# A change to a kernel

A Trainium2 kernel in raw Bass. Each change is traced through the code before it is run; then its result is given, and at the end why.

## The inputs

From the reference program:

~~~python
D_MODEL = 1024
BATCH = 1
SEQ = 256
DEPTH = 1
PLE_DIM = 256
MIX_WIDTH = D_MODEL
GDN_WIDTH = MIX_WIDTH // 2
HGRN_WIDTH = MIX_WIDTH - GDN_WIDTH
HEAD_DIM = 128
GDN_HEADS = GDN_WIDTH // HEAD_DIM
HGRN_HEADS = HGRN_WIDTH // HEAD_DIM
CONV_WIDTH = 4
GDN_CHUNK = 64
HGRN_CHUNK = 16
D_FF = 4 * D_MODEL
EPS = 1e-6
OFF_GDN_QKV = 0
OFF_GDN_Z = OFF_GDN_QKV + 3 * GDN_WIDTH
OFF_GDN_A = OFF_GDN_Z + GDN_WIDTH
OFF_GDN_B = OFF_GDN_A + GDN_HEADS
OFF_HG_F = OFF_GDN_B + GDN_HEADS
OFF_HG_I = OFF_HG_F + HGRN_WIDTH
OFF_HG_Q = OFF_HG_I + HGRN_WIDTH
OFF_HG_G = OFF_HG_Q + HGRN_WIDTH
IN_COLS = OFF_HG_G + HGRN_WIDTH
N_META = 16
D_MIX = D_MODEL
D_SC = D_MIX // 2
D_CF = D_MIX - D_SC
N_GROUPS_SC = 8
N_GROUPS_CF = 8
SC_WIDTH = 3
CF_WIDTH = 31
D_IN = 3 * D_SC + 2 * D_CF
PEER_HEADS = 8
PEER_N_KEYS = 128
PEER_N_EXPERTS = PEER_N_KEYS * PEER_N_KEYS
PEER_D_KEY = 256
PEER_D_HALF = PEER_D_KEY // 2
PEER_TOPK = 16
PEER_CHUNK = 256
_drawn_inputs = setup_inputs
def setup_inputs(seed=0):
    out = dict(first_inputs(seed))
    for name, value in second_inputs(seed + 1).items():
        if name != "x":
            out[name + "_2"] = value
    return out
def setup_inputs(seed=0):
    import zlib
    import numpy as np
    out = dict(_drawn_inputs(seed))
    spreads = {}
    factors = {'gdn_a_log': 3.465,
     'gdn_dt_bias': 7.044,
     'gdn_norm': 3.982,
     'hgrn_norm': 3.323,
     'post_mix_norm': 2.894,
     'pre_mlp_norm': 3.158,
     'post_mlp_norm': 9.367,
     'ple_norm': 17.365,
     'norm_mix_g_2': 3.244,
     'cf_conv_b_2': 10.276,
     'cf_ln_g_2': 26.144,
     'cf_ln_b_2': 25.012,
     'out_norm_g_sc_2': 29.18,
     'out_norm_g_cf_2': 25.795,
     'norm_ffn_g_2': 19.804,
     'final_norm_g_2': 8.018}
    for name, (base, spread) in spreads.items():
        noise = np.random.default_rng([zlib.crc32(name.encode()), seed]).standard_normal(out[name].shape)
        drawn = base * np.exp(spread * noise) if base else spread * noise
        out[name] = __import__('jax').numpy.asarray(drawn.astype(out[name].dtype))
    for name, factor in factors.items():
        out[name] = (out[name] * factor).astype(out[name].dtype)
    return out
~~~

## The kernel

This version passes the check below. Parts that the changes do not touch are left out, as marked.

~~~python
from contextlib import ExitStack
import concourse.bass as bass
from concourse import mybir
F32 = mybir.dt.float32
U32 = mybir.dt.uint32
F32R = mybir.dt.float32r
BF16 = mybir.dt.bfloat16
ALU = mybir.AluOpType
ACT = mybir.ActivationFunctionType
AX_X = mybir.AxisListType.X
P = 128
D = 1024
T = 256
NT = T // P
KD = D // P
HALF = 512
NH = 4
NC = NH * NT
META = 16
FF = 4096
EPS = 1e-6
SC_TAPS, CF_TAPS, GDN_TAPS = 3, 31, 4
NHH = 16
TOPK = 16
PEER_H = 8
N_KEYS = 128
LEVELS = 7
BIG = 1e30
LOWEST = -3.4028235e38
R = 4
S = 2
TILES_FQ = 8
TILES_QKV = 12
TILES_ZI = 8
TILES_G = 4
TILES_OUT = 8
MLP_ROUNDS = FF // P // 8
G_QKV = TILES_FQ
G_ZI = G_QKV + TILES_QKV
G_G = G_ZI + TILES_ZI
G_OUT = G_G + TILES_G
G_MLP = G_OUT + TILES_OUT
G_PLE = G_MLP + MLP_ROUNDS * 16
G_GATE = G_PLE + 2
G_IN2 = G_GATE + 8
G_OUT2 = G_IN2 + 20
G_WQ = G_OUT2 + 8
G_KEYS = G_WQ + 16
G_PEER = G_KEYS + 2
G_END = G_PEER + 2 * N_KEYS
PAD = 2
PEER_BODY = 4
G_V = G_PEER + N_KEYS
U_TOP = NHH * NT
U_SUMS = U_TOP + (PEER_H + 1) * NT
U_PICKED = 76
assert G_PEER % R == 0 and G_MLP % R == 0 and G_END % R == 0 and PEER_BODY % R == 0
COLS = {}
_at = 0
for _name, _n in (("pre_mix", 8), ("head_norm", 2), ("pre_mlp", 8), ("mix2", 8), ("ffn2", 8),
                  ("gdn_conv", 12 * GDN_TAPS), ("sc_conv", 4 * SC_TAPS), ("cf_conv", 4 * CF_TAPS),
# ... lines 62 to 64 left out
NCOLS = _at
C_IDENT, C_ONES, C_TRI, C_LAST = 0, 128, 256, 384
C_MASK = 512
C_MASKT = C_MASK + LEVELS * P
C_BIAS = C_MASKT + LEVELS * P
C_BIAST = C_BIAS + P
C_IOTA = C_BIAST + P
C_IOTA16 = C_IOTA + P
C_NEGHALF = C_IOTA16 + 16
C_EPS = C_NEGHALF + 16
NCONST = C_EPS + 1
def two_stack_kernel(nc, x_in, pT_in, consts_in, cols_in, rows_in, small_in, wab_in, meta_in,
                     stream_in, out):
    ctx = ExitStack()
    with ctx:
        def sb(name, shape, dt=F32):
            return ctx.enter_context(nc.sbuf_tensor(name, shape, dt))
        def sem(name):
            return ctx.enter_context(nc.semaphore(name))
        ARENA = 32768
        arena_at = (nc.sbuf_base + 31) // 32 * 32
        arena = sb("arena", [P, ARENA])
        ring = sb("ring", [P, R, D])
        w_hi = sb("w_hi", [P, S, D], F32R)
        w_lo = sb("w_lo", [P, S, D], F32R)
# ... lines 90 to 95 left out
        idxT = sb("idxT", [P, 3, T])
        hot1, hot2 = (consts[:, at:at + 1024].rearrange("p (a n e) -> p a n e", a=2, n=4)
                      for at in (C_TRI, C_TRI + 1024))
# ... lines 99 to 101 left out
        bank = [ctx.enter_context(nc.psum_tensor(f"bank{b}", [P, HALF], F32)) for b in range(8)]
# ... lines 103 to 117 left out
        def split_area(name, *shape):
            n = 1
            for x in shape:
                n *= x
            both = []
            taken[0] = (taken[0] + 7) // 8 * 8
            for part in ("hi", "lo"):
                t = nc.alloc_sbuf_tensor_at(f"{name}_{part}", [P, *shape], F32R, offset=arena_at + 4 * taken[0])
                area(n)
                both.append(t)
            return both
# ... lines 129 to 187 left out
        act_all = arena[:, :].rearrange("p (e t) -> p e t", t=T)
        u_free = 84
# ... lines 190 to 205 left out
        ones = consts[:, C_ONES:C_ONES + P]
        iota = consts[:, C_IOTA:C_IOTA + P]
# ... lines 208 to 214 left out
        def block_scale(n, k):
            if n == 1:
                return col("head_norm", k // NH)
            return col(block_cols[n], k) if block_cols[n] else 1.0
        def conv_c(blk, c):
            return conv[:, blk + c // 2, (c % 2) * P:(c % 2 + 1) * P]
        def pair(buf, m):
            return buf[:, 2 * m:2 * m + 2, :].rearrange("p t n -> p (t n)")
        def cc(buf, c):
            return buf[:, c:c + 1]
        def quad(buf, b):
            return buf[:, 4 * b:4 * b + 4, :]
        def bank4(b):
            return bank[b][:, :].rearrange("p (c n) -> p c n", c=4)
        def over(a, n):
            return a.unsqueeze(1).to_broadcast([P, n, a.shape[-1]])
        def spread(a, n):
            return a.unsqueeze(2).to_broadcast([P, a.shape[-1], n])
        def col(name, i):
            return cols[:, COLS[name] + i:COLS[name] + i + 1]
# ... lines 235 to 256 left out
        rstd = [mstat[:, 84:86], mstat[:, 86:88]]
        mss = mstat[:, 88:92]
        zeros = sb("zeros", [P, P // 2])
        slot_full = [sem(f"slot_full{s}") for s in range(R)]
        hi_done = sem("hi_done")
        lo_done = sem("lo_done")
        hi_used = sem("hi_used")
        tiles_done = sem("tiles_done")
# ... lines 265 to 310 left out
        pk_full, pk_out, hot1_ready, hot2_ready, g_full, w_out = (
            sem("pk_full"), sem("pk_out"), sem("hot1_ready"), sem("hot2_ready"), sem("g_full"), sem("w_out"))
        gel_out, wgt_out, peer_full = sem("gel_out"), sem("wgt_out"), sem("peer_full")
        wab_split, pT_high, pT_split = sem("wab_split"), sem("pT_high"), sem("pT_split")
        mid_step, wgt_step = sem("mid_step"), sem("wgt_step")
        dist2_ready, square2_ready = sem("dist2_ready"), sem("square2_ready")
        yT_high, yT_ready, qT_high = sem("yT_high"), sem("yT_ready"), sem("qT_high")
        Y_AT = [5, 6, 7, 8, 1, 2, 3, 4]
        block = ctx.enter_context(nc.Block())
        @block.sync
        def _(sp_eng):
            for s in range(R):
                sp_eng.dma_start(ring[:, s, :], stream_in[s]).then_inc(slot_full[s], 16)
            with sp_eng.Fori(1, G_END // R) as i:
                for s in range(R):
                    sp_eng.wait_ge(lo_done, i * R + (s - R + 1))
                    sp_eng.dma_start(ring[:, s, :], stream_in[bass.ds(i * R + s, 1), :, :].rearrange("a p n -> p (a n)"))\
                          .then_inc(slot_full[s], 16)
            for s in range(PAD):
                sp_eng.wait_ge(lo_done, G_END + s - R + 1)
                sp_eng.dma_start(ring[:, s, :], stream_in[G_END + s]).then_inc(slot_full[s], 16)
            sp_eng.wait_ge(normed_done, 2 * 6 + 2)
            sp_eng.dma_start(out.rearrange("b (t p) d -> p (b t) d", p=P), normed).then_inc(out_done, 16)
            sp_eng.wait_ge(out_done, 16)
        @block.tensor
        def _(pe):
            def tile(g):
                pe.wait_ge(hi_done, g + 1)
                return g % S, g + 1
            def product(o, a, b, first, last):
                nc.tensor.matmul(o, a[0], b[0], start=first, stop=False)
                nc.tensor.matmul(o, a[0], b[1], start=False, stop=False)
                return nc.tensor.matmul(o, a[1], b[0], start=False, stop=last)
            def cut(parts, o):
                return parts[0][:, o], parts[1][:, o]
            def hT_cut(k, o):
                return hT_hi[:, k, o], hT_lo[:, k, o]
            def hT_block(n, k):
                pe.wait_ge(tr_lo, KD * n + k + 1)
            def transposes(n):
                src = transposed[n]
                def block(k, t):
                    o = (k % 2) * T + t * P
                    return nc.tensor.transpose(bank[k // 2][:, o:o + P], src[:, t, k * P:(k + 1) * P], ident)
                pe.wait_ge(normed_done, 2 * n + 1)
                for k in range(KD):
                    block(k, 0)
                pe.wait_ge(normed_done, 2 * n + 2)
                for b in range(4):
                    block(2 * b, 1)
                    block(2 * b + 1, 1).then_inc(tr_full, 1)
# ... lines 362 to 377 left out
            def out_block(w, o, cols_of, stage=None):
                blocks = iter(range(KD))
                passes(w, [(o, hT_cut(k, cols_of), slice(k * P, (k + 1) * P), True, k == 0, k == KD - 1)
                           for k in range(KD)],
                       None if stage is None else lambda: hT_block(stage, next(blocks)))
            def row_tile(w, lhs_of, b0, first, last):
                passes(w, [(bank[b0 + 2 * t + c][:, :], lhs_of(t), slice(c * HALF, (c + 1) * HALF), False, first, last)
                           for t in range(NT) for c in range(2)])
            def rows_out(g0, n, lhs, b0=0, stage=None):
                for k in range(n):
                    w = tile(g0 + k)
                    if stage is not None:
                        hT_block(stage, k)
                    row_tile(w, lambda t: lhs(k, t), b0, k == 0, k == n - 1)
            def hT_lhs(k, t):
                return hT_cut(k, slice(t * P, (t + 1) * P))
# ... lines 394 to 399 left out
            def free_a(m):
                if m < 4:
                    pe.wait_ge(meta_out, 1)
                elif m - 4 < 8:
                    pe.wait_ge(fq_out, m - 3)
                else:
                    pe.wait_ge(conv_out, m - 4 - 8 + 1)
# ... lines 407 to 512 left out
            def heads(b, lhs, rhs_of):
                for hd in range(NH):
                    mm = nc.tensor.matmul(bank[b][:, hd * P:(hd + 1) * P], lhs(hd), rhs_of(hd), start=True, stop=True)
                return mm
            def hcol(buf):
                return lambda hd: buf[:, hd * P:(hd + 1) * P]
# ... lines 519 to 534 left out
            def open_sums(opening):
                for b in range(4):
                    mm = nc.tensor.matmul(bank[b][:, :], zb, zb.unsqueeze(1).to_broadcast([P, HALF // P, P]),
                                          start=opening, stop=not opening)
                return mm
# ... lines 540 to 562 left out
            def taken_in2(j):
                if j < 8:
                    pe.wait_ge(gg_out if j % 2 == 0 else u_out, j // 2 + 1)
                else:
                    pe.wait_ge((cg_out, m_out, bg_out)[(j - 8) % 3], (j - 8) // 3 + 1)
# ... lines 568 to 575 left out
            def column_sums(b, operand):
                for k in range(NH):
                    mm = nc.tensor.matmul(bank[b][:, 0:T], ones, operand[:, k, :], start=(k == 0), stop=(k == NH - 1))
                return mm
# ... lines 580 to 590 left out
            for m in range(NHH):
# ... lines 592 to 594 left out
                out_block(w, bank[4 + m % 4][:, 0:T], slice(0, T), 5 if m == 0 else None)
            pe.wait_ge(qT_out, NHH)
            for n in range(2):
                slot, low = tile(G_KEYS + n)
                pe.wait_ge(lo_done, low)
                for t in range(NT):
                    for q in range(8):
# ... lines 602 to 607 left out
                high.then_inc(hi_used, 1)
                mm.then_inc(tiles_done, 1)
            pe.wait_ge(sc_out, 8)
            with pe.Fori(0, N_KEYS // PEER_BODY) as i:
                for j in range(PEER_BODY):
                    g = G_PEER + j
                    pe.wait_ge(hi_done, i * PEER_BODY + (g + 1))
                    pe.wait_ge(gel_out, i * PEER_BODY + j + 1)
                    out_block((g % S, i * PEER_BODY + (g + 1)), bank[4 + j][:, 0:T], slice(0, T))
            pe.wait_ge(picked_done, NT)
            for j in range(3):
                for t in range(NT):
                    mm = nc.tensor.transpose(bank[j][:, t * P:(t + 1) * P], picked[:, t, j, :], ident)
            mm.then_inc(pk_full, 1)
            pe.sem_inc(g_full, 2)
            pe.wait_ge(pk_out, 1)
            with pe.Fori(0, T // 8) as i:
                for half in range(2):
                    pe.wait_ge(hot1_ready, i * 2 + half + 1)
                    pe.wait_ge(hot2_ready, i * 2 + half + 1)
                    pe.wait_ge(w_out, i * 2 + half + 1)
                    for n in range(4):
                        mm = nc.tensor.matmul(bank[half][:, n * P:(n + 1) * P], hot2[:, half, n, :],
                                              hot1[:, half, n, :], start=True, stop=True)
                    mm.then_inc(g_full, 1)
            pe.wait_ge(w_out, 2 + T // 4)
            open_sums(True)
            with pe.Fori(0, N_KEYS // PEER_BODY) as i:
                for j in range(PEER_BODY):
                    g = G_V + j
                    pe.wait_ge(hi_done, i * PEER_BODY + (g + 1))
                    pe.wait_ge(wgt_out, i * PEER_BODY + j + 1)
                    row_tile((g % S, i * PEER_BODY + (g + 1)),
# ... lines 641 to 644 left out
        def _(act):
            steps = [0]
            def link(ins):
                ins.then_inc(act_step, 1)
                steps[0] += 1
                act.wait_ge(act_step, steps[0])
            def squares(n, halves, updates=None):
                if n:
                    act.wait_ge(ssq_done, 4 * n)
                for q, a in enumerate(halves):
                    if updates and q % 2 == 0:
                        act.wait_ge(added, updates - 1 + q // 2)
                    nc.scalar.activation(normed[:, q // 2, (q % 2) * HALF:(q % 2 + 1) * HALF], a, ACT.Square,
                                         accum_out=ssq[n % 2][:, q:q + 1]).then_inc(ssq_done, 1)
            def his(g0, n):
                for g in range(g0, g0 + n):
                    hi(g + S)
            def halves(buf):
                return [buf[:, t, c * HALF:(c + 1) * HALF] for t in range(NT) for c in range(2)]
            def blocks_out(n):
                for k in range(KD):
                    if k % 2 == 0:
                        act.wait_ge(tr_full, 4 * n + k // 2 + 1)
                    src = bank[k // 2][:, (k % 2) * T:(k % 2 + 1) * T]
                    nc.scalar.activation(hT_hi[:, k, hT_at[n]:hT_at[n] + T], src, ACT.Copy, scale=block_scale(n, k))\
                        .then_inc(tr_hi, 1)
            def hi(g, round_=0, per=0):
                act.wait_ge(slot_full[g % R], round_ * (16 * per // R) + 16 * (g // R + 1))
                if g >= S:
                    act.wait_ge(hi_used, round_ * per + (g - S + 1))
                    act.wait_ge(lo_done, round_ * per + (g - S + 1))
                nc.scalar.activation(w_hi[:, g % S, :], ring[:, g % R, :], ACT.Copy).then_inc(hi_done, 1)
# ... lines 677 to 704 left out
            def conv_silu(m):
                act.wait_ge(conv_out, m + 1)
                nc.scalar.activation(conv[:, m, :], conv[:, m, :], ACT.Silu).then_inc(silu_out, 1)
# ... lines 708 to 845 left out
            for m in range(NHH):
                his(G_WQ + m, 1)
                act.wait_ge(tiles_done, G_WQ + m + 1)
                nc.scalar.activation(qT_hi[:, m, :], bank[4 + m % 4][:, 0:T], ACT.Copy).then_inc(qT_high, 1)
            his(G_KEYS, 2)
            act.wait_ge(tiles_done, G_KEYS + 2)
            for b in range(8):
                nc.scalar.activation(scores[:, 4 * b:4 * b + 4, :], bank4(b), ACT.Copy)\
                    .then_inc(sc_out, 1)
            def gelu_rounds(first, last):
                with act.Fori(first, last) as i:
                    for j in range(PEER_BODY):
                        g = G_PEER + j
                        hi(g + S, i, PEER_BODY)
                        act.wait_ge(tiles_done, i * PEER_BODY + (g + 1))
                        nc.scalar.activation(act_all[:, bass.ds(i * PEER_BODY + j, 1), :].rearrange("p a t -> p (a t)"),
                                             bank[4 + j][:, 0:T], ACT.Gelu_apprx_tanh).then_inc(gel_out, 1)
            gelu_rounds(0, U_SUMS // PEER_BODY + 1)
            act.wait_ge(gate_in, 1)
            nc.scalar.activation(top, topx, ACT.Exp).then_inc(gate_exp, 1)
            gelu_rounds(U_SUMS // PEER_BODY + 1, u_free // PEER_BODY)
            act.wait_ge(picked_done, NT)
            gelu_rounds(u_free // PEER_BODY, N_KEYS // PEER_BODY)
            with act.Fori(0, T // 8) as i:
                for half in range(2):
                    rows_e2 = hot2[:, half, :, :].rearrange("p n e -> p (n e)")
                    act.wait_ge(dist2_ready, i * 2 + half + 1)
                    nc.scalar.activation(rows_e2, rows_e2, ACT.Square).then_inc(square2_ready, 1)
                    act.wait_ge(square2_ready, i * 2 + half + 1)
                    nc.scalar.activation(rows_e2, rows_e2, ACT.Relu, scale=-1.0, bias=ones[:, 0:1]).then_inc(hot2_ready, 1)
            def wgt_high(j, at):
                nc.scalar.activation(wgt_hi[:, j % 2, :], act_all[:, at, :], ACT.Copy).then_inc(wgt_step, 1)
            act.wait_ge(w_out, 2 + T // 4)
            wgt_high(0, 0)
            wgt_high(1, 1)
            with act.Fori(0, N_KEYS // PEER_BODY - 1) as i:
                for j in range(PEER_BODY):
                    hi(G_V + j + S, i, PEER_BODY)
                    act.wait_ge(tiles_done, i * PEER_BODY + (G_V + j + 1))
                    nc.scalar.activation(wgt_hi[:, j % 2, :],
                                         act_all[:, bass.ds(i * PEER_BODY + (j + 2), 1), :].rearrange("p a t -> p (a t)"),
                                         ACT.Copy).then_inc(wgt_step, 1)
            for n in range(N_KEYS - PEER_BODY, N_KEYS):
                hi(G_V + n + S)
                if n + 2 < N_KEYS:
                    act.wait_ge(tiles_done, G_V + n + 1)
                    wgt_high(n, n + 2)
            act.wait_ge(peer_full, 1)
# ... lines 894 to 897 left out
        def _(pool):
            steps = [0]
            def link(ins):
                ins.then_inc(pool_step, 1)
                steps[0] += 1
                pool.wait_ge(pool_step, steps[0])
            def inv_rms(n):
                pool.wait_ge(ssq_done, 4 * (n + 1))
                q = ssq[n % 2].rearrange("p (t c) -> p t c", t=NT)
                link(nc.gpsimd.tensor_tensor(ms[n % 2], q[:, :, 0], q[:, :, 1], ALU.add))
                link(nc.gpsimd.tensor_scalar(ms[n % 2], ms[n % 2], 1.0 / D, EPS, ALU.mult, ALU.add))
                nc.gpsimd.tensor_tensor(rstd[n % 2], ms[n % 2], neghalf[:, 0:NT], ALU.pow).then_inc(rstd_done, 1)
            pool.wait_ge(front_in, 80)
            inv_rms(0)
            pool.wait_ge(meta_sq, 1)
            link(nc.gpsimd.tensor_scalar(mss[0:META, 1:2], mss[0:META, 0:1], 1.0 / D, EPS, ALU.mult, ALU.add))
            nc.gpsimd.tensor_tensor(mss[0:META, 2:3], mss[0:META, 1:2], neghalf[0:META, 0:1], ALU.pow)\
                .then_inc(meta_rstd, 1)
            for l in range(1, LEVELS + 1):
                pool.wait_ge(att_out, l + 1)
                pool.wait_ge(att_sum, l)
                nc.gpsimd.tensor_tensor(attT, attT, atmp[:, l % 2, :, :], ALU.add).then_inc(att_sum, 1)
            pool.wait_ge(nsum_out, 1)
            nc.gpsimd.tensor_tensor(rqk, rqk, neghalf, ALU.pow).then_inc(rqk_done, 1)
            with pool.Fori(0, LEVELS) as i:
                pool.wait_ge(kk_out, 1)
                pool.wait_ge(decays, 2)
                pool.wait_ge(t_out, i * 2 + 1)
                nc.gpsimd.tensor_tensor(lvl, lmat, consts[:, bass.ds(i * P + C_MASK, P)].unsqueeze(1).to_broadcast([P, NC, P]),
                                        ALU.mult).then_inc(lvl_ready, 1)
            pool.wait_ge(hsum_done, 1)
            link(nc.gpsimd.tensor_scalar(hsum, hsum, 1.0 / P, EPS, ALU.mult, ALU.add))
            nc.gpsimd.tensor_tensor(hr, hsum, neghalf, ALU.pow).then_inc(hr_done, 1)
            for n in range(1, 6):
                inv_rms(n)
            pool.wait_ge(lo_done, G_IN2 + 8 + S)
            for g in range(G_IN2 + 8 + S, G_OUT2 + S):
                pool.wait_ge(hi_done, g + 1)
                pool.wait_ge(tiles_done, g - S + 1)
                nc.gpsimd.tensor_tensor(w_lo[:, g % S, :], ring[:, g % R, :], w_hi[:, g % S, :].bitcast(F32),
                                        ALU.subtract).then_inc(lo_done, 1)
            inv_rms(6)
            pool.wait_ge(pk_out, 1)
            with pool.Fori(0, T // 8) as i:
                for half in range(2):
                    pool.wait_ge(g_full, i * 2 + half + 1)
                    nc.gpsimd.tensor_tensor(hot2[:, half, :, :], over(iota, 4),
                                            spread(idxT[:, 1, bass.ds(i * 8 + 4 * half, 4)], P), ALU.subtract)\
                        .then_inc(dist2_ready, 1)
            inv_rms(7)
        @block.vector
        def _(dve):
            steps = [0]
            def link(ins):
                ins.then_inc(dve_step, 1)
                steps[0] += 1
                dve.wait_ge(dve_step, steps[0])
            def normalise(n, stage):
                dve.wait_ge(rstd_done, n + 1)
                for t in range(NT):
                    nc.vector.tensor_scalar(normed[:, t, :], h[:, t, :], rstd[n % 2][:, t:t + 1], None, ALU.mult)\
                        .then_inc(normed_done, 1)
            def blocks_out(n):
                for k in range(KD):
                    if k % 2 == 0:
                        dve.wait_ge(tr_hi, KD * n + k + 2)
                    src = bank[k // 2][:, (k % 2) * T:(k % 2 + 1) * T]
                    o = slice(hT_at[n], hT_at[n] + T)
                    nc.vector.scalar_tensor_tensor(hT_lo[:, k, o], src, block_scale(n, k), hT_hi[:, k, o].bitcast(F32),
                                                   ALU.mult, ALU.subtract).then_inc(tr_lo, 1)
            def lo(g, round_=0, per=0):
                dve.wait_ge(hi_done, round_ * per + (g + 1))
                if g >= S:
                    dve.wait_ge(tiles_done, round_ * per + (g - S + 1))
                nc.vector.tensor_tensor(w_lo[:, g % S, :], ring[:, g % R, :], w_hi[:, g % S, :].bitcast(F32),
                                        ALU.subtract).then_inc(lo_done, 1)
            def los(g0, n):
                for g in range(g0, g0 + n):
                    lo(g + S)
            def scaled_rows(n, b0, row, dst):
                dve.wait_ge(rstd_done, n + 1)
                for t in range(NT):
                    for c in range(2):
                        o = slice(c * HALF, (c + 1) * HALF)
                        ins = nc.vector.scalar_tensor_tensor(dst[:, t, o], bank[b0 + 2 * t + c][:, :],
                                                             rstd[n % 2][:, t:t + 1], rows[:, row, o], ALU.mult, ALU.mult)
                        ins.then_inc(scaled_out, 1)
                dve.wait_ge(scaled_out, 4 * {1: 1, 3: 2, 4: 3}[n])
            def add_rows(src):
                for t in range(NT):
                    nc.vector.tensor_tensor(h[:, t, :], h[:, t, :], src[:, t, :], ALU.add).then_inc(added, 1)
# ... lines 989 to 1272 left out
            for j, (acc, gain, at) in enumerate(((cfacc, "on_cf", 4), (scacc, "on_sc", 0))):
# ... lines 1274 to 1279 left out
                for b in range(NH):
                    dve.wait_ge(yT_high, NH * j + b + 1)
                    nc.vector.tensor_tensor(yT_lo[:, at + b, :], yT[:, at + b, :], yT_hi[:, at + b, :].bitcast(F32),
                                            ALU.subtract).then_inc(yT_ready, 1)
            dve.wait_ge(lo_done, G_OUT2 + S)
            los(G_OUT2, 8)
            dve.wait_ge(tiles_done, G_OUT2 + 8)
            for t in range(NT):
                for c in range(2):
# ... lines 1289 to 1294 left out
            for m in range(NHH):
                los(G_WQ + m, 1)
                dve.wait_ge(qT_high, m + 1)
                nc.vector.tensor_tensor(qT_lo[:, m, :], bank[4 + m % 4][:, 0:T], qT_hi[:, m, :].bitcast(F32),
                                        ALU.subtract).then_inc(qT_out, 1)
            los(G_KEYS, 2)
            def top16(values, work, out_vals, out_idx):
                link(nc.vector.max(out_vals[:, 0:8], values))
                nc.vector.max_index(out_idx[:, 0:8].bitcast(U32), out_vals[:, 0:8], values)
                link(nc.vector.match_replace(work, out_vals[:, 0:8], values, LOWEST))
                link(nc.vector.max(out_vals[:, 8:16], work))
                link(nc.vector.max_index(out_idx[:, 8:16].bitcast(U32), out_vals[:, 8:16], work))
            def row(buf, at):
                return buf[:, bass.ds(at, 1), :].rearrange("p a n -> p (a n)")
            for n in range(U_TOP):
                dve.wait_ge(sc_out, n // 4 + 1)
                lo(G_PEER + n + S)
                top16(scores[:, n, :], scores2, vals[:, n, :], idx[:, n, :])
            link(nc.vector.tensor_copy(idxf.rearrange("p t h k -> p (t h k)"),
                                       idx.rearrange("p n k -> p (n k)").bitcast(U32)))
            u = G_PEER + U_TOP
            for t in range(NT):
                lo(u + S)
                two = vals[:, t * NHH:(t + 1) * NHH, :].rearrange("p (h two) k -> p h two k", two=2)
                v1 = two[:, :, 0, :].unsqueeze(3).to_broadcast([P, PEER_H, TOPK, TOPK])
                v2 = two[:, :, 1, :].unsqueeze(2).to_broadcast([P, PEER_H, TOPK, TOPK])
                link(nc.vector.tensor_tensor(cand.rearrange("p h (a b) -> p h a b", a=TOPK), v1, v2, ALU.add))
                for hd in range(PEER_H):
                    lo(u + 1 + hd + S)
                    top16(cand[:, hd, :], cand2, top[:, t, hd, :], pos[:, t, hd, :])
                u += 1 + PEER_H
            nc.vector.tensor_tensor(topx, top, top[:, :, :, 0:1].to_broadcast([P, NT, PEER_H, TOPK]), ALU.subtract)\
                .then_inc(gate_in, 1)
            for t in range(NT):
                for j, (op, arg) in enumerate(((ALU.logical_shift_right, 4), (ALU.bitwise_and, 15))):
                    link(nc.vector.tensor_scalar(posh.bitcast(U32), pos[:, t, :, :].rearrange("p h k -> p (h k)").bitcast(U32),
                                                 arg, None, op))
                    link(nc.vector.tensor_copy(posf.rearrange("p h k -> p (h k)"), posh.bitcast(U32)))
                    key = idxf[:, t, :, :].rearrange("p (h two) k -> p h two k", two=2)[:, :, j, :]
                    for half in range(2):
                        hs = slice(half * PEER_H // 2, (half + 1) * PEER_H // 2)
                        shape = [P, PEER_H // 2, TOPK, TOPK]
                        lo(u + S)
                        link(nc.vector.tensor_tensor(eq[:, hs, :, :], posf[:, hs, :].unsqueeze(3).to_broadcast(shape),
                                                     iota16.unsqueeze(1).unsqueeze(1).to_broadcast(shape), ALU.is_equal))
                        lo(u + 1 + S)
                        link(nc.vector.tensor_tensor(eq[:, hs, :, :], eq[:, hs, :, :],
                                                     key[:, hs, :].unsqueeze(2).to_broadcast(shape), ALU.mult))
                        lo(u + 2 + S)
                        nc.vector.tensor_reduce(picked[:, t, j, half * P // 2:(half + 1) * P // 2],
                                                eq[:, hs, :, :].rearrange("p h k n -> p (h k) n"), axis=AX_X, op=ALU.add)
                        u += 3
            dve.wait_ge(gate_exp, 1)
            for t in range(NT):
                lo(u + S)
                link(nc.vector.tensor_reduce(gsum[:, t, :], top[:, t, :, :], axis=AX_X, op=ALU.add))
                link(nc.vector.reciprocal(grec[:, t, :], gsum[:, t, :]))
                nc.vector.tensor_tensor(picked[:, t, 2, :].rearrange("p (h k) -> p h k", h=PEER_H), top[:, t, :, :],
                                        spread(grec[:, t, :], TOPK), ALU.mult).then_inc(picked_done, 1)
                u += 1
            assert u == G_PEER + U_PICKED and U_PICKED % PEER_BODY == 0
            with dve.Fori(U_PICKED // PEER_BODY, N_KEYS // PEER_BODY) as i:
                for j in range(PEER_BODY):
                    lo(G_PEER + j + S, i, PEER_BODY)
            dve.wait_ge(pk_full, 1)
            for j in range(3):
                link(nc.vector.tensor_copy(idxT[:, j, :], bank[j][:, 0:T]))
            dve.sem_inc(pk_out, 1)
            def hot1_rows(half, at):
                for n in range(4):
                    tok = bass.ds(at + n, 1)
                    ins = nc.vector.tensor_scalar(hot1[:, half, n, :], iota, idxT[:, 0, tok], idxT[:, 2, tok],
                                                  ALU.is_equal, ALU.mult)
                ins.then_inc(hot1_ready, 1)
            def gated(half, at, g):
                dve.wait_ge(g_full, g + 3)
                four = act_all[:, :, bass.ds(at, 4)]
                nc.vector.tensor_tensor(four, four, bank[half][:, :].rearrange("p (n e) -> p e n", n=4), ALU.mult)\
                    .then_inc(w_out, 1)
            dve.wait_ge(gel_out, 4 + N_KEYS)
            dve.sem_inc(w_out, 2)
            hot1_rows(0, 0)
            with dve.Fori(0, T // 8 - 1) as i:
                for half in range(2):
                    hot1_rows(1 - half, i * 8 + 4 * (half + 1))
                    gated(half, i * 8 + 4 * half, i * 2 + half)
            hot1_rows(1, T - 4)
            gated(0, T - 8, T // 4 - 2)
            gated(1, T - 4, T // 4 - 1)
            def wgt_low(j, at, n):
                dve.wait_ge(wgt_step, n + 1)
                nc.vector.tensor_tensor(wgt_lo[:, j % 2, :], at, wgt_hi[:, j % 2, :].bitcast(F32), ALU.subtract)\
                    .then_inc(wgt_out, 1)
            dve.wait_ge(w_out, 2 + T // 4)
            wgt_low(0, act_all[:, 0, :], 0)
            wgt_low(1, act_all[:, 1, :], 1)
            with dve.Fori(0, N_KEYS // PEER_BODY - 1) as i:
# ... lines 1392 to 1429 left out
    def feature_blocks(w):
        return w.reshape(KD, P, -1, P).transpose(2, 1, 0, 3).reshape(-1, P, D)
    def per_feature(v):
        return v.reshape(-1, P).T
    w_in, w_in2 = a["w_in"][0], a["w_in_2"][0]
    o = {"qkv": 0, "z": 1536, "a": 2048, "f": 2056, "i": 2568, "q": 3080, "g": 3592}
    def part(name, n=HALF):
        return w_in[:, o[name]:o[name] + n]
# ... lines 1438 to 1461 left out
    def taps(w):
        return w.reshape(w.shape[0], -1, P).transpose(2, 1, 0).reshape(P, -1)
# ... lines 1464 to 1481 left out
def kernel(**inputs):
# ... lines 1483 to 1487 left out
    for name, v in _layout(np, {k: np.asarray(v) for k, v in inputs.items()}).items():
        v = np.ascontiguousarray(v)
        arrays[f"in_{name}"] = v
        args.append(nc.dram_tensor(f"in_{name}", v.shape, F32, kind="ExternalInput").ap())
    out = nc.dram_tensor("out_h", (1, T, D), F32, kind="ExternalOutput").ap()
# ... lines 1493 to 1496 left out
~~~

## The check

Each version is built for the chip and then run in the instruction-level simulator with its race detector on. The run must end, and the outputs must be finite and agree with the reference within bounds. A version can fail by a data race, a semaphore race, a deadlock, NaN or inf, wrong values, a read of memory that it has not written, or a refusal by the build. The simulator fills memory that was never written with NaN and refuses most reads of bytes that still belong to an earlier tile.

## Change 1, to the kernel above

~~~diff
--- before.py
+++ after.py
@@ -51,10 +51,13 @@
 PAD = 2
 PEER_BODY = 4
 G_V = G_PEER + N_KEYS
-U_TOP = NHH * NT
-U_SUMS = U_TOP + (PEER_H + 1) * NT
-U_PICKED = 76
+ROUTED = 56
+U_EXP = 44
+GROUPS = T // 4
+PAIRED = ROUTED + 2
+TAIL = PAIRED + GROUPS
 assert G_PEER % R == 0 and G_MLP % R == 0 and G_END % R == 0 and PEER_BODY % R == 0
+assert ROUTED % PEER_BODY == 0 and U_EXP % PEER_BODY == 0 and TAIL <= N_KEYS
 COLS = {}
 _at = 0
 for _name, _n in (("pre_mix", 8), ("head_norm", 2), ("pre_mlp", 8), ("mix2", 8), ("ffn2", 8),
@@ -257,6 +260,7 @@
         rstd = [mstat[:, 84:86], mstat[:, 86:88]]
         mss = mstat[:, 88:92]
         zeros = sb("zeros", [P, P // 2])
+        gel = sb("gel", [P, 2, T])
         slot_full = [sem(f"slot_full{s}") for s in range(R)]
         hi_done = sem("hi_done")
         lo_done = sem("lo_done")
@@ -311,9 +315,9 @@
         pk_full, pk_out, hot1_ready, hot2_ready, g_full, w_out = (
             sem("pk_full"), sem("pk_out"), sem("hot1_ready"), sem("hot2_ready"), sem("g_full"), sem("w_out"))
         gel_out, wgt_out, peer_full = sem("gel_out"), sem("wgt_out"), sem("peer_full")
+        hot1_eq, late_out = sem("hot1_eq"), sem("late_out")
         wab_split, pT_high, pT_split = sem("wab_split"), sem("pT_high"), sem("pT_split")
         mid_step, wgt_step = sem("mid_step"), sem("wgt_step")
-        dist2_ready, square2_ready = sem("dist2_ready"), sem("square2_ready")
         yT_high, yT_ready, qT_high = sem("yT_high"), sem("yT_ready"), sem("qT_high")
         Y_AT = [5, 6, 7, 8, 1, 2, 3, 4]
         block = ctx.enter_context(nc.Block())
@@ -608,7 +612,7 @@
                 high.then_inc(hi_used, 1)
                 mm.then_inc(tiles_done, 1)
             pe.wait_ge(sc_out, 8)
-            with pe.Fori(0, N_KEYS // PEER_BODY) as i:
+            with pe.Fori(0, ROUTED // PEER_BODY) as i:
                 for j in range(PEER_BODY):
                     g = G_PEER + j
                     pe.wait_ge(hi_done, i * PEER_BODY + (g + 1))
@@ -619,18 +623,30 @@
                 for t in range(NT):
                     mm = nc.tensor.transpose(bank[j][:, t * P:(t + 1) * P], picked[:, t, j, :], ident)
             mm.then_inc(pk_full, 1)
-            pe.sem_inc(g_full, 2)
-            pe.wait_ge(pk_out, 1)
-            with pe.Fori(0, T // 8) as i:
-                for half in range(2):
-                    pe.wait_ge(hot1_ready, i * 2 + half + 1)
-                    pe.wait_ge(hot2_ready, i * 2 + half + 1)
-                    pe.wait_ge(w_out, i * 2 + half + 1)
-                    for n in range(4):
-                        mm = nc.tensor.matmul(bank[half][:, n * P:(n + 1) * P], hot2[:, half, n, :],
-                                              hot1[:, half, n, :], start=True, stop=True)
-                    mm.then_inc(g_full, 1)
-            pe.wait_ge(w_out, 2 + T // 4)
+            def expert_tile(e):
+                w = tile(G_PEER + e)
+                pe.wait_ge(gel_out, e + 1)
+                out_block(w, bank[4 + e % 4][:, 0:T], slice(0, T))
+            def gate_group(s):
+                half = s % 2
+                pe.wait_ge(hot1_ready, s + 1)
+                pe.wait_ge(hot2_ready, s + 1)
+                if s >= 2:
+                    pe.wait_ge(w_out, s - 1)
+                else:
+                    pe.wait_ge(pk_out, 1)
+                for n in range(4):
+                    mm = nc.tensor.matmul(bank[half][:, n * P:(n + 1) * P], hot2[:, half, n, :],
+                                          hot1[:, half, n, :], start=True, stop=True)
+                mm.then_inc(g_full, 1)
+            for e in range(ROUTED, PAIRED):
+                expert_tile(e)
+            for s in range(GROUPS):
+                expert_tile(PAIRED + s)
+                gate_group(s)
+            for e in range(TAIL, N_KEYS):
+                expert_tile(e)
+            pe.wait_ge(w_out, GROUPS)
             open_sums(True)
             with pe.Fori(0, N_KEYS // PEER_BODY) as i:
                 for j in range(PEER_BODY):
@@ -860,24 +876,34 @@
                         act.wait_ge(tiles_done, i * PEER_BODY + (g + 1))
                         nc.scalar.activation(act_all[:, bass.ds(i * PEER_BODY + j, 1), :].rearrange("p a t -> p (a t)"),
                                              bank[4 + j][:, 0:T], ACT.Gelu_apprx_tanh).then_inc(gel_out, 1)
-            gelu_rounds(0, U_SUMS // PEER_BODY + 1)
+            gelu_rounds(0, U_EXP // PEER_BODY)
             act.wait_ge(gate_in, 1)
             nc.scalar.activation(top, topx, ACT.Exp).then_inc(gate_exp, 1)
-            gelu_rounds(U_SUMS // PEER_BODY + 1, u_free // PEER_BODY)
+            gelu_rounds(U_EXP // PEER_BODY, ROUTED // PEER_BODY)
             act.wait_ge(picked_done, NT)
-            gelu_rounds(u_free // PEER_BODY, N_KEYS // PEER_BODY)
-            with act.Fori(0, T // 8) as i:
-                for half in range(2):
-                    rows_e2 = hot2[:, half, :, :].rearrange("p n e -> p (n e)")
-                    act.wait_ge(dist2_ready, i * 2 + half + 1)
-                    nc.scalar.activation(rows_e2, rows_e2, ACT.Square).then_inc(square2_ready, 1)
-                    act.wait_ge(square2_ready, i * 2 + half + 1)
-                    nc.scalar.activation(rows_e2, rows_e2, ACT.Relu, scale=-1.0, bias=ones[:, 0:1]).then_inc(hot2_ready, 1)
+            def gelu_split(e, gated):
+                hi(G_PEER + e + S)
+                act.wait_ge(tiles_done, G_PEER + e + 1)
+                src = bank[4 + e % 4]
+                if gated:
+                    if e >= PAIRED + 2:
+                        act.wait_ge(late_out, e - PAIRED - 1)
+                    ins = nc.scalar.activation(gel[:, e % 2, 0:gated], src[:, 0:gated], ACT.Gelu_apprx_tanh)
+                if gated < T:
+                    ins = nc.scalar.activation(act_all[:, e, gated:T], src[:, gated:T], ACT.Gelu_apprx_tanh)
+                ins.then_inc(gel_out, 1)
+            for e in range(ROUTED, PAIRED):
+                gelu_split(e, 0)
+            for s in range(GROUPS):
+                gelu_split(PAIRED + s, 4 * s + 4)
+            for e in range(TAIL, N_KEYS):
+                gelu_split(e, T)
             def wgt_high(j, at):
                 nc.scalar.activation(wgt_hi[:, j % 2, :], act_all[:, at, :], ACT.Copy).then_inc(wgt_step, 1)
-            act.wait_ge(w_out, 2 + T // 4)
+            act.wait_ge(w_out, GROUPS)
             wgt_high(0, 0)
             wgt_high(1, 1)
+            act.wait_ge(late_out, N_KEYS - PAIRED)
             with act.Fori(0, N_KEYS // PEER_BODY - 1) as i:
                 for j in range(PEER_BODY):
                     hi(G_V + j + S, i, PEER_BODY)
@@ -937,13 +963,37 @@
                 nc.gpsimd.tensor_tensor(w_lo[:, g % S, :], ring[:, g % R, :], w_hi[:, g % S, :].bitcast(F32),
                                         ALU.subtract).then_inc(lo_done, 1)
             inv_rms(6)
-            pool.wait_ge(pk_out, 1)
-            with pool.Fori(0, T // 8) as i:
-                for half in range(2):
-                    pool.wait_ge(g_full, i * 2 + half + 1)
-                    nc.gpsimd.tensor_tensor(hot2[:, half, :, :], over(iota, 4),
-                                            spread(idxT[:, 1, bass.ds(i * 8 + 4 * half, 4)], P), ALU.subtract)\
-                        .then_inc(dist2_ready, 1)
+            def lo_at(g, round_=0):
+                pool.wait_ge(hi_done, round_ * PEER_BODY + (g + 1))
+                pool.wait_ge(tiles_done, round_ * PEER_BODY + (g - S + 1))
+                nc.gpsimd.tensor_tensor(w_lo[:, g % S, :], ring[:, g % R, :], w_hi[:, g % S, :].bitcast(F32),
+                                        ALU.subtract).then_inc(lo_done, 1)
+            pool.wait_ge(lo_done, G_PEER + S)
+            with pool.Fori(0, ROUTED // PEER_BODY) as i:
+                for j in range(PEER_BODY):
+                    if (j + S) % PEER_BODY == PEER_BODY - 1:
+                        pool.wait_ge(lo_done, i * PEER_BODY + (G_PEER + j + S + 1))
+                    else:
+                        lo_at(G_PEER + j + S, i)
+            def lo_after(e):
+                g = G_PEER + e + S
+                if g % PEER_BODY == PEER_BODY - 1:
+                    pool.wait_ge(lo_done, g + 1)
+                else:
+                    lo_at(g)
+            def gate_rows(s):
+                pool.wait_ge(hot1_eq, s + 1)
+                nc.gpsimd.tensor_tensor(hot1[:, s % 2, :, :], hot1[:, s % 2, :, :],
+                                        spread(idxT[:, 2, 4 * s:4 * s + 4], P), ALU.mult).then_inc(hot1_ready, 1)
+            for e in range(ROUTED, PAIRED):
+                lo_after(e)
+            gate_rows(0)
+            for s in range(GROUPS):
+                if s + 1 < GROUPS:
+                    gate_rows(s + 1)
+                lo_after(PAIRED + s)
+            for e in range(TAIL, N_KEYS):
+                lo_after(e)
             inv_rms(7)
         @block.vector
         def _(dve):
@@ -1306,23 +1356,27 @@
                 link(nc.vector.max_index(out_idx[:, 8:16].bitcast(U32), out_vals[:, 8:16], work))
             def row(buf, at):
                 return buf[:, bass.ds(at, 1), :].rearrange("p a n -> p (a n)")
-            for n in range(U_TOP):
+            fourths = iter(range(G_PEER + PEER_BODY - 1, G_PEER + ROUTED + S, PEER_BODY))
+            def fourth_lo():
+                g = next(fourths)
+                dve.wait_ge(lo_done, g)
+                lo(g)
+            for n in range(NHH * NT):
                 dve.wait_ge(sc_out, n // 4 + 1)
-                lo(G_PEER + n + S)
+                if n % 5 == 4:
+                    fourth_lo()
                 top16(scores[:, n, :], scores2, vals[:, n, :], idx[:, n, :])
             link(nc.vector.tensor_copy(idxf.rearrange("p t h k -> p (t h k)"),
                                        idx.rearrange("p n k -> p (n k)").bitcast(U32)))
-            u = G_PEER + U_TOP
             for t in range(NT):
-                lo(u + S)
                 two = vals[:, t * NHH:(t + 1) * NHH, :].rearrange("p (h two) k -> p h two k", two=2)
                 v1 = two[:, :, 0, :].unsqueeze(3).to_broadcast([P, PEER_H, TOPK, TOPK])
                 v2 = two[:, :, 1, :].unsqueeze(2).to_broadcast([P, PEER_H, TOPK, TOPK])
                 link(nc.vector.tensor_tensor(cand.rearrange("p h (a b) -> p h a b", a=TOPK), v1, v2, ALU.add))
                 for hd in range(PEER_H):
-                    lo(u + 1 + hd + S)
+                    if hd % 4 == 1:
+                        fourth_lo()
                     top16(cand[:, hd, :], cand2, top[:, t, hd, :], pos[:, t, hd, :])
-                u += 1 + PEER_H
             nc.vector.tensor_tensor(topx, top, top[:, :, :, 0:1].to_broadcast([P, NT, PEER_H, TOPK]), ALU.subtract)\
                 .then_inc(gate_in, 1)
             for t in range(NT):
@@ -1331,61 +1385,72 @@
                                                  arg, None, op))
                     link(nc.vector.tensor_copy(posf.rearrange("p h k -> p (h k)"), posh.bitcast(U32)))
                     key = idxf[:, t, :, :].rearrange("p (h two) k -> p h two k", two=2)[:, :, j, :]
+                    if j == 0:
+                        fourth_lo()
                     for half in range(2):
                         hs = slice(half * PEER_H // 2, (half + 1) * PEER_H // 2)
                         shape = [P, PEER_H // 2, TOPK, TOPK]
-                        lo(u + S)
                         link(nc.vector.tensor_tensor(eq[:, hs, :, :], posf[:, hs, :].unsqueeze(3).to_broadcast(shape),
                                                      iota16.unsqueeze(1).unsqueeze(1).to_broadcast(shape), ALU.is_equal))
-                        lo(u + 1 + S)
                         link(nc.vector.tensor_tensor(eq[:, hs, :, :], eq[:, hs, :, :],
                                                      key[:, hs, :].unsqueeze(2).to_broadcast(shape), ALU.mult))
-                        lo(u + 2 + S)
                         nc.vector.tensor_reduce(picked[:, t, j, half * P // 2:(half + 1) * P // 2],
                                                 eq[:, hs, :, :].rearrange("p h k n -> p (h k) n"), axis=AX_X, op=ALU.add)
-                        u += 3
             dve.wait_ge(gate_exp, 1)
             for t in range(NT):
-                lo(u + S)
                 link(nc.vector.tensor_reduce(gsum[:, t, :], top[:, t, :, :], axis=AX_X, op=ALU.add))
                 link(nc.vector.reciprocal(grec[:, t, :], gsum[:, t, :]))
                 nc.vector.tensor_tensor(picked[:, t, 2, :].rearrange("p (h k) -> p h k", h=PEER_H), top[:, t, :, :],
                                         spread(grec[:, t, :], TOPK), ALU.mult).then_inc(picked_done, 1)
-                u += 1
-            assert u == G_PEER + U_PICKED and U_PICKED % PEER_BODY == 0
-            with dve.Fori(U_PICKED // PEER_BODY, N_KEYS // PEER_BODY) as i:
-                for j in range(PEER_BODY):
-                    lo(G_PEER + j + S, i, PEER_BODY)
+            for _ in range(G_PEER + PEER_BODY - 1, G_PEER + ROUTED + S, PEER_BODY):
+                g = next(fourths, None)
+                if g is not None:
+                    dve.wait_ge(lo_done, g)
+                    lo(g)
+            iota_bank = bank[3][:, 0:P]
+            nc.vector.tensor_copy(iota_bank, iota)
             dve.wait_ge(pk_full, 1)
             for j in range(3):
                 link(nc.vector.tensor_copy(idxT[:, j, :], bank[j][:, 0:T]))
             dve.sem_inc(pk_out, 1)
-            def hot1_rows(half, at):
-                for n in range(4):
-                    tok = bass.ds(at + n, 1)
-                    ins = nc.vector.tensor_scalar(hot1[:, half, n, :], iota, idxT[:, 0, tok], idxT[:, 2, tok],
-                                                  ALU.is_equal, ALU.mult)
-                ins.then_inc(hot1_ready, 1)
-            def gated(half, at, g):
-                dve.wait_ge(g_full, g + 3)
-                four = act_all[:, :, bass.ds(at, 4)]
-                nc.vector.tensor_tensor(four, four, bank[half][:, :].rearrange("p (n e) -> p e n", n=4), ALU.mult)\
-                    .then_inc(w_out, 1)
-            dve.wait_ge(gel_out, 4 + N_KEYS)
-            dve.sem_inc(w_out, 2)
-            hot1_rows(0, 0)
-            with dve.Fori(0, T // 8 - 1) as i:
-                for half in range(2):
-                    hot1_rows(1 - half, i * 8 + 4 * (half + 1))
-                    gated(half, i * 8 + 4 * half, i * 2 + half)
-            hot1_rows(1, T - 4)
-            gated(0, T - 8, T // 4 - 2)
-            gated(1, T - 4, T // 4 - 1)
+            def hot_rows(s):
+                half, tok = s % 2, slice(4 * s, 4 * s + 4)
+                if s >= 2:
+                    dve.wait_ge(g_full, s - 1)
+                nc.vector.tensor_tensor(hot1[:, half, :, :], over(iota_bank, 4), spread(idxT[:, 0, tok], P), ALU.is_equal)\
+                    .then_inc(hot1_eq, 1)
+                nc.vector.tensor_tensor(hot2[:, half, :, :], over(iota_bank, 4), spread(idxT[:, 1, tok], P), ALU.is_equal)\
+                    .then_inc(hot2_ready, 1)
+            def gated(s):
+                to, n = PAIRED + s, slice(4 * s, 4 * s + 4)
+                got = bank[s % 2][:, :].rearrange("p (n e) -> p e n", n=4)
+                dve.wait_ge(g_full, s + 1)
+                dve.wait_ge(gel_out, 4 + to)
+                nc.vector.tensor_tensor(act_all[:, 0:to, n], act_all[:, 0:to, n], got[:, 0:to, :], ALU.mult)
+                nc.vector.tensor_copy(act_all[:, to:, n], got[:, to:, :]).then_inc(w_out, 1)
+            def late(e, groups):
+                dve.wait_ge(gel_out, 4 + e + 1)
+                dve.wait_ge(w_out, groups)
+                nc.vector.tensor_tensor(act_all[:, e, 0:4 * groups], act_all[:, e, 0:4 * groups],
+                                        gel[:, e % 2, 0:4 * groups], ALU.mult).then_inc(late_out, 1)
+                g = G_PEER + e + S
+                if g % PEER_BODY == PEER_BODY - 1:
+                    dve.wait_ge(lo_done, g)
+                    lo(g)
+            hot_rows(0)
+            for s in range(GROUPS):
+                if s + 1 < GROUPS:
+                    hot_rows(s + 1)
+                gated(s)
+                late(PAIRED + s, s + 1)
+            for e in range(TAIL, N_KEYS):
+                late(e, GROUPS)
+            dve.wait_ge(lo_done, G_V + S)
             def wgt_low(j, at, n):
                 dve.wait_ge(wgt_step, n + 1)
                 nc.vector.tensor_tensor(wgt_lo[:, j % 2, :], at, wgt_hi[:, j % 2, :].bitcast(F32), ALU.subtract)\
                     .then_inc(wgt_out, 1)
-            dve.wait_ge(w_out, 2 + T // 4)
+            dve.wait_ge(w_out, GROUPS)
             wgt_low(0, act_all[:, 0, :], 0)
             wgt_low(1, act_all[:, 1, :], 1)
             with dve.Fori(0, N_KEYS // PEER_BODY - 1) as i:
~~~

### Trace

1. Hunks in order.
- Constants: `U_TOP`, `U_SUMS` and `U_PICKED` go; ROUTED 56, U_EXP 44, GROUPS 64, PAIRED 58 and TAIL 122 come.
- New SBUF `gel` [P, 2, 256]; new semaphores `hot1_eq` and `late_out`; `dist2_ready` and `square2_ready` go.
- PE: the expert loop is cut to 56 experts; the picked transposes follow, then expert tiles paired with gate groups on banks 0 and 1, then the tail.
- ACT: gelu rounds 0..10, Exp, rounds 11..13, then `gelu_split`; the hot2 Square/Relu goes; waits on `w_out` and `late_out`.
- Pool: takes three of every four `w_lo` tiles, multiplies hot1 by the gates; the hot2 subtraction goes.
- DVE: `fourth_lo` replaces `lo` inside the routing; iota is copied into bank 3; `hot_rows`, `gated` and `late` replace `hot1_rows` and the old `gated`.

2. Constants. G_QKV 8, G_ZI 20, G_G 28, G_OUT 32, G_MLP 40, G_PLE 40+64=104, G_GATE 106, G_IN2 114, G_OUT2 134, G_WQ 142, G_KEYS 158, G_PEER 160, G_V 288. The asserts hold: 56 and 44 divide by 4, and TAIL is 122 of 128. The SBUF total cannot be formed because allocations are left out; `gel` adds 2 KiB per partition.

3. PE head. Does the removed `pe.sem_inc(g_full, 2)` leave a wait short? `gated(s)` now waits `g_full, s + 1` and `hot_rows(s)` waits `s - 1`, both without the old offset of 2. `w_out` is likewise rebased: `gate_group(s)` waits `s - 1`, and the end waits 64. The counts agree.

4. ACT rounds against the fourths. Rounds 0..10 cover experts 0..43 and issue `hi` up to 160+43+2=205. Before `gate_in`, DVE consumes 6 fourths (n = 4, 9, 14, 19, 24, 29) and 4 more (hd = 1, 5 for two t), giving 163..199. `hi(199)` comes at e=37, before ACT waits on `gate_in`. After `gate_in` the two `j == 0` sites take 203 and 207; `hi(207)` comes at e=45, after Exp, and `gate_in` is already posted. No cycle arises here.

5. The rest of the fourths. The iterator is `range(G_PEER + PEER_BODY - 1, G_PEER + ROUTED + S, PEER_BODY)`, that is range(163, 218, 4): 163, 167, ..., 215, 14 tiles. Twelve are consumed in routing; the trailing loop takes 211 and 215 and then meets None. Tile 219 is not in it, since the stop is 218.

6. Pool's loop. It starts on `lo_done` at 162, after DVE's `los(G_KEYS, 2)` made tiles 160 and 161.
- First trip: j=0 makes tile 162; j=1 has (1+2)%4=3 and waits 164 for DVE's tile 163; j=2 and j=3 make 164 and 165.
- Middle trip, i=7: makes 190, waits 192 for DVE's 191, makes 192 and 193.
- Last trip, i=13: makes 214, waits 216 for DVE's 215, makes 216 and 217. `lo_done` is then 218.

DVE's `dve.wait_ge(lo_done, g)` before `lo(g)` and Pool's wait for g+1 after it order the two incrementers, so the shared semaphore is chained.

7. Who makes tiles 218 and 219? Pool goes on with `for e in range(ROUTED, PAIRED): lo_after(e)`. For e=56, g=160+56+2=218, 218%4=2, so Pool makes it and `lo_done` becomes 219. For e=57, g=219, 219%4=3, so Pool executes `pool.wait_ge(lo_done, g + 1)`, which needs 220 and expects DVE to make tile 219.

8. Does DVE make tile 219 elsewhere? Its new `lo` calls after the fourths are in `late(e, groups)`, first called as `late(PAIRED + 0, 1)`: e=58, g=220, 220%4=0, so no `lo`. The first one it makes is 223 at e=61. The old `dve.Fori(U_PICKED // PEER_BODY, ...)`, which would have reached 219, is removed. Tile 219 lies between the fourths' last (215) and `late`'s first (223) and has no producer.

9. Can the engines pass without it? Pool stands before `gate_rows(0)`, so `hot1_ready` stays 0. PE may finish expert 58 (tile 218, `lo_done` 219), then `gate_group(0)` waits `hot1_ready, s + 1`, which is 1, so `g_full` stays 0. DVE runs `hot_rows(0)` and `hot_rows(1)` (no `g_full` wait for s<2), then `gated(0)` waits `g_full` at 1. ACT's `hi(221)`, at e=59, waits `lo_done` at 220. Sync also needs further `lo_done` to refill the ring. All of these depend on Pool or on tile 219. DVE's left-out lines after this point lie behind `gated(0)` on the same stream, so they cannot supply the increment.

10. Could anything be met earlier? `iota_bank` in bank 3 is written after DVE has waited `sc_out` to 8, so ACT's read of bank 3 is over; PE's following transposes use banks 0..2. DVE's links on the `idxT` copies also stand before the first read of `iota_bank`. Pool's new operands, `w_lo`, `ring`, `w_hi`, `hot1` and `idxT`, are all SBUF, which matters because the Trainium skill's PSUM page forbids GpSimd any PSUM access. `hot_rows` and `gated` take one PSUM tensor input each, within that page's limit of one for VectorE.

11. Remaining places. Group s multiplies experts below 58+s and copies its gates into the rest. Expert 58+s' keeps columns from 4s'+4 in `act_all` and puts the first 4s'+4 in `gel`; in its row the columns that ACT writes and those into which DVE copies gates are disjoint. `late_out` at e-59 frees the `gel` slot used two experts earlier. The scratch above entry 84 is past `picked_done` on ACT, and on DVE past `pk_full`. These places hold by count but lie mostly beyond the stall.

12. Weighing. The missing producer of tile 219 is fixed by integer ranges and happens on every schedule: `lo_done` stops at 219 while Pool, and behind it PE, DVE and ACT, need more. No earlier race or illegal operand shows in the printed lines. The forecast is that the kernel hangs shortly after the routing, with Pool waiting for `lo_done` 220.

Verdict before the run: it deadlocks (chance of passing: 3 in 100).

### Result

The version deadlocked.

~~~text
DeadlockException: Deadlock detected!
simulate(): machine quiescent with 5 timeline(s) still parked — deadlock:
  Core 0: PL waits for DVE, DVE waits for PE, PE waits for PL.
  The program has branches, so an instruction said to be still to come may never run.
  Core 0: PL is stuck at I-7731 (EventSemaphore, just before kernel.py:986): lo_done (Sem105) is 219 and must be >= 220. DVE I-9962 (TensorTensor, kernel.py:1022) would add 1, but comes 27 instructions after I-9923, where DVE is stuck; 77 more instructions would add to it.
  Core 0: DVE is stuck at I-9923 (EventSemaphore, just before kernel.py:1429): g_full (Sem220) is 0 and must be >= 1. PE I-3378 (Matmult, kernel.py:639) would add 1, but comes 4 instructions after I-3374, where PE is stuck; 63 more instructions would add to it.
  Core 0: PE is stuck at I-3374 (EventSemaphore, just before kernel.py:639): hot1_ready (Sem218) is 0 and must be >= 1. PL I-7732 (TensorTensor, kernel.py:986) would add 1, but comes 1 instruction after I-7731, where PL is stuck; 63 more instructions would add to it.
  Core 0: ACT is stuck at I-6907 (EventSemaphore, just before kernel.py:692): hi_used (Sem106) is 219 and must be >= 220. PE I-3396 (Matmult, kernel.py:378) would add 1, but comes 21 instructions after I-3374, where PE is stuck; 72 more instructions would add to it.
  Core 0: SP is stuck at I-10768 (FusedRegOps, just before kernel.py:331): lo_done (Sem105) is 219 and must be >= 220. PL I-7737 (TensorTensor, kernel.py:969) would add 1, but comes 4 instructions after I-7731, where PL is stuck; 77 more instructions would add to it.
~~~

## Trying a fix

Steps 5, 7 and 8 found this fault: `lo_done` stays at 219 because tile 219 has no producer. Pool's wait for 220 withholds `hot1_ready` 1 from PE, whose `g_full` 1 DVE awaits. ACT, at `hi_used` 219, and SP are parked behind them.

~~~diff
--- before.py
+++ after.py
@@ -1357,5 +1357,5 @@
             def row(buf, at):
                 return buf[:, bass.ds(at, 1), :].rearrange("p a n -> p (a n)")
-            fourths = iter(range(G_PEER + PEER_BODY - 1, G_PEER + ROUTED + S, PEER_BODY))
+            fourths = iter(range(G_PEER + PEER_BODY - 1, G_PEER + PAIRED + S, PEER_BODY))
             def fourth_lo():
                 g = next(fourths)
~~~

The stop becomes 220, so the trailing DVE loop makes 211, 215 and 219. Tile 219 waits for `lo_done` 219 from Pool, `hi_done` 220 and expert 57, none of which needs `pk_out`. From 223 on, `late` supplies every fourth tile, and the count reaches 290. No memory is added. The paired phase has never run, so a hidden race or a slip in left-out lines remains the risk, but the printed counts agree. Chance of passing: 82 in 100.

The patched version passed the check.

The run confirms that tile 219 was the only missing `lo_done` increment the check met; no chip ran the patched version. It cures the fault. It gives up an overlap: DVE waits for expert 57 before copying iota and `idxT`, though PE raises `pk_full` earlier. By the printed waits, making 219 after `hot_rows(0)` instead would keep it (not run). The forecast's "has never run" is false: the failing run stopped inside that phase, at `gate_group(0)`, past expert 58.

## Why change 1 failed

The deciding rule comes from the code: each increment that a wait needs must have a producer that can reach it without first passing something that depends on that wait. Before the change DVE alone made these tiles, counted by `n`, then by `u` and then by a `dve.Fori` from `U_PICKED // PEER_BODY`, with an assert at the seam. A chip would hang too (not run): the Trainium skill's hang page lists unsatisfiable semaphore waits as a cause.

The trace in hindsight. The trace's forecast was right, and steps 5 to 8 decided it. Step 8 has a false clause: the removed `dve.Fori(U_PICKED // PEER_BODY, ...)` began at tile 160+76+2 = 238 and never reached 219. The old kernel made tile 219 in the routing, at `lo(u + 1 + S)` with u = `G_PEER` + 56; that tile's lack of a producer in the new code stands. Step 9 is incomplete on one point, "`hi(221)`, at e=59, waits `lo_done` at 220": `hi` first waits for `hi_used` 220, and ACT is parked there, before its `lo_done` wait. The conclusion is unaffected. Step 11's words on the scratch above entry 84 rest on a left-out layout. Its later accesses were reached only in the patched version, which passed.

To carry over. When tiles that increment one semaphore are divided between two engines over several loops, list every tile number with its producer across the loop boundaries, and check that each is made before the first wait in its producer's own stream that depends on it.
